# A change to a kernel

A Trainium2 kernel in raw Bass. Each change is traced through the code before it is run; then its result is given, and at the end why.

## The inputs

From the reference program:

~~~python
D_MODEL = 2048
BATCH = 1
SEQ = 256
DEPTH = 1
CHUNK = 64
WINDOW = 128
WINDOW_CHUNKS = WINDOW // CHUNK
ATTN_WIDTH = D_MODEL // 2
ATTN_HEAD_DIM = 64
ATTN_HEADS = ATTN_WIDTH // ATTN_HEAD_DIM
ATTN_KV_HEADS = max(1, ATTN_HEADS // 8)
ATTN_KV_WIDTH = ATTN_KV_HEADS * ATTN_HEAD_DIM
RET_WIDTH = D_MODEL - ATTN_WIDTH
RET_HEADS = 4
RET_HEAD_DIM = RET_WIDTH // RET_HEADS
D_MIX = ATTN_WIDTH + RET_WIDTH
D_FF = ((8 * D_MODEL // 3 + 255) // 256) * 256
ROPE_BASE = 10000.0
EPS = 1e-6
IN_SPLITS = (ATTN_WIDTH, ATTN_KV_WIDTH, ATTN_KV_WIDTH, RET_WIDTH, RET_WIDTH, RET_WIDTH, RET_WIDTH)
D_IN = sum(IN_SPLITS)
kernel_name = 'hybrid_swa_sink_retention_macaron'
_drawn_inputs = setup_inputs
def setup_inputs(seed: int = 0) -> dict:
    key = jax.random.key(seed)
    ks = jax.random.split(key, 16)
    def normal(k, shape, scale):
        return jax.random.normal(k, shape, jnp.float32) * scale
    return {
        'x': normal(ks[0], (BATCH, SEQ, D_MODEL), 1.0),
        'norm_ffn1_w': 1.0 + normal(ks[1], (DEPTH, D_MODEL), 0.02),
        'ffn1_w_gate': normal(ks[2], (DEPTH, D_MODEL, D_FF), D_MODEL ** -0.5),
        'ffn1_w_up': normal(ks[3], (DEPTH, D_MODEL, D_FF), D_MODEL ** -0.5),
        'ffn1_w_down': normal(ks[4], (DEPTH, D_FF, D_MODEL), D_FF ** -0.5),
        'norm_mix_w': 1.0 + normal(ks[5], (DEPTH, D_MODEL), 0.02),
        'w_in': normal(ks[6], (DEPTH, D_MODEL, D_IN), D_MODEL ** -0.5),
        'attn_sinks': normal(ks[7], (DEPTH, ATTN_HEADS), 1.0),
        'ret_gn_w': 1.0 + normal(ks[8], (DEPTH, RET_WIDTH), 0.02),
        'w_out': normal(ks[9], (DEPTH, D_MIX, D_MODEL), D_MIX ** -0.5),
        'norm_ffn2_w': 1.0 + normal(ks[10], (DEPTH, D_MODEL), 0.02),
        'ffn2_w_gate': normal(ks[11], (DEPTH, D_MODEL, D_FF), D_MODEL ** -0.5),
        'ffn2_w_up': normal(ks[12], (DEPTH, D_MODEL, D_FF), D_MODEL ** -0.5),
        'ffn2_w_down': normal(ks[13], (DEPTH, D_FF, D_MODEL), D_FF ** -0.5),
        'norm_final_w': 1.0 + normal(ks[14], (D_MODEL,), 0.02),
    }
def setup_inputs(seed=0):
    import zlib
    import numpy as np
    out = dict(_drawn_inputs(seed))
    spreads = {}
    factors = {'norm_ffn1_w': 5.322,
     'norm_mix_w': 3.399,
     'attn_sinks': 171.817,
     'ret_gn_w': 64.432,
     'norm_ffn2_w': 32.869,
     'norm_final_w': 21.64}
    for name, (base, spread) in spreads.items():
        noise = np.random.default_rng([zlib.crc32(name.encode()), seed]).standard_normal(out[name].shape)
        drawn = base * np.exp(spread * noise) if base else spread * noise
        out[name] = __import__('jax').numpy.asarray(drawn.astype(out[name].dtype))
    for name, factor in factors.items():
        out[name] = (out[name] * factor).astype(out[name].dtype)
    return out
~~~

## The kernel

This version passes the check below. Parts that the changes do not touch are left out, as marked.

~~~python
from contextlib import ExitStack
import numpy as np
import concourse.bass as bass
from concourse import mybir
P = 128
D = 2048
SEQ = 256
T = SEQ // P
KT = D // P
F = 5632
W = 512
NF = F // W
ND = D // W
D_IN = 5376
WI = 448
NI = D_IN // WI
CH = 64
HD = 64
KV = 2
QUAD = 4
NQ = 16 // QUAD
RH = 4
RD = 256
A_K, A_V, R_Q, R_V, R_G = 1024, 1152, 1280, 3328, 4352
EPS = 1e-6
RAW = 4
LEAD = 4
HALF = 2 * W
G_FFN = [0, 3 * NF + NI + 4]
G_IN = 3 * NF
G_OUT = G_IN + NI
HALVES = 8 * (G_FFN[1] + 3 * NF)
X_FFN = [2, 2 + 4 * NF + 8]
X_OUT = 2 + 4 * NF
FFN1, MIX, FFN2, FINAL = range(4)
PAIRS = KT // 2
LATE = 2
XT_PIECES = [(0, 2), (2, 4), (4, 8), (8, 12), (12, 16)]
XT_PIECE_OF_PAIR = [next(i for i, (a, b) in enumerate(XT_PIECES) if a <= 2 * p < b) for p in range(PAIRS)]
EARLY = 2
ALU = mybir.AluOpType
ACT = mybir.ActivationFunctionType
AX = mybir.AxisListType
F32 = mybir.dt.float32
F32R = mybir.dt.float32r
BF16 = mybir.dt.bfloat16
def build(nc, x_d, xT_d, norms_d, g1, u1, d1, w_in, sinks_d, gn_d, w_out, g2, u2, d2, fw_d, ident_d, cos_d, sin_d,
          decay_d, out_d):
    ffn_w = [(g1, u1, d1), (g2, u2, d2)]
    with ExitStack() as ctx:
        def sb(name, shape, dt=F32, stack=ctx):
            return stack.enter_context(nc.sbuf_tensor(name, shape, dt))
        def sem(name):
            return ctx.enter_context(nc.semaphore(name))
        ident = sb("ident", [P, P])
        norms = sb("norms", [P, 3, KT])
        gn_w = sb("gn_w", [P, 8])
        sinks = sb("sinks", [P, NQ * T * QUAD])
        neg_sinks = sb("neg_sinks", [P, NQ * T * QUAD])
        sq = sb("sq", [P, 4, T, ND])
        ms = sb("ms", [P, 4, T])
        ms_eps = sb("ms_eps", [P, 4, T])
        rstd = sb("rstd", [P, 4, T])
        minus_half = sb("minus_half", [P, T])
        lmax = sb("lmax", [P, T * QUAD])
        neg_m = sb("neg_m", [P, T * QUAD])
        sink_m = sb("sink_m", [P, T * QUAD])
        sink_e = sb("sink_e", [P, T * QUAD])
        den = sb("den", [P, T * QUAD])
        den2 = sb("den2", [P, T * QUAD])
        rden = sb("rden", [P, T * QUAD])
# ... lines 72 to 77 left out
        x = sb("x", [P, T, D])
        xT_hi = sb("xT_hi", [P, KT, SEQ], F32R)
        xT_lo = sb("xT_lo", [P, KT, SEQ], F32R)
        raw = sb("raw", [P, RAW, 4 * W])
        w_hi = sb("w_hi", [P, LEAD, 2, W], F32R)
# ... lines 83 to 88 left out
        with ExitStack() as ffn:
            hT_hi = sb("hT_hi", [P, 4, SEQ], F32R, ffn)
            hT_lo = sb("hT_lo", [P, 4, SEQ], F32R, ffn)
            sg = sb("sg", [P, T, W], F32, ffn)
            h = sb("h", [P, T, W], F32, ffn)
# ... lines 94 to 103 left out
        sb("off_line", [P, 32])
        attT_hi = sb("attT_hi", [P, KT // 2, SEQ], F32R)
        attT_lo = sb("attT_lo", [P, KT // 2, SEQ], F32R)
        last_hT_hi, last_hT_lo = attT_hi[:, 0:4, :], attT_lo[:, 0:4, :]
        rot_a = q_in[:].rearrange("p t (q c) -> p t q c", q=2)
        rot_b = qT_full[:, 0, :].rearrange("p (t q c) -> p t q c", t=T, q=2)
        rqT = probs[:].rearrange("p t h c -> p (t h c)")[:, 0:2 * SEQ].rearrange("p (k s) -> p k s", k=2)
        rkT = probs[:].rearrange("p t h c -> p (t h c)")[:, 2 * SEQ:4 * SEQ].rearrange("p (k s) -> p k s", k=2)
        scores = probsT[:, 0, 0:3 * P]
        y_raw = probsT[:, 1, :].rearrange("p (t c) -> p t c", t=T)
        y = att
        xT_raw = proj[:].rearrange("p t c -> p (t c)")[:, 0:KT * SEQ].rearrange("p (k s) -> p k s", k=KT)
        final_w = proj[:, 0, 0:D]
        normed = proj[:, :, D:2 * D]
        ps = ctx.enter_context(nc.psum_tensor("ps", [P, 8, W], F32))
        B_GATE, B_UP, B_DOWN = 0, 2, 4
# ... lines 120 to 140 left out
        h_ready = sem("h_ready")
        hT_turned = sem("hT_turned")
        hT_hi_ready = sem("hT_hi_ready")
        hT_lo_ready = sem("hT_lo_ready")
        x_added = sem("x_added")
# ... lines 146 to 193 left out
        def x_bank(norm, p):
            return (0, 1, 2, 3, 4, 5, 2, 3)[p]
        def f32(ap):
            return ap.bitcast(F32)
        def rot_view(half, head):
            qk = proj[:, :, R_Q:R_V].rearrange("p t (q h d) -> p t q h d", q=2, h=RH)
            return qk[:, :, :, head, half * (RD // 2):(half + 1) * (RD // 2)]
        @block.sync
        def _(sp):
            def load(g, s, src, width=W):
                if not (isinstance(g, int) and g == 0):
                    sp.wait_ge(lo_ready, 8 * g + 2 * s - 6)
                dst = raw[:, s, :].rearrange("p (k c) -> p k c", k=4)[:, :, 0:width]
                sp.dma_start(dst, src).then_inc(raw_loaded[s], 16)
            def rows(w, r0, c0, width=W):
                return w[bass.ds(r0, 4 * P), bass.ds(c0, width)].rearrange("(k p) c -> p k c", p=P)
            def load_ffn_in(f, g, i, loaded=0):
                for part in range(2):
                    for s in range(4):
                        if 4 * part + s >= loaded:
                            load(g + part, s, rows(ffn_w[f][part], 4 * P * s, i * W))
            def load_ffn_down(f, g, i):
                for s in range(4):
                    load(g, s, rows(ffn_w[f][2], i * W, s * W))
# ... lines 218 to 244 left out
            with sp.Fori(0, NI) as b:
                for s in range(4):
                    load(b + G_IN, s, rows(w_in, 4 * P * s, b * WI, WI), WI)
            for part in range(2):
                for n in range(ND):
                    for u in range(2):
                        s = 2 * (n % 2) + u
                        load(G_OUT + 2 * part + n // 2, s, rows(w_out, D // 2 * part + 4 * P * u, n * W))
            load_ffn(1)
            ov = out_d.rearrange("(t p) c -> p t c", p=P)
# ... lines 255 to 260 left out
        def _(pe):
            def half(g, k, a_hi, a_lo, kt, bank, first, last, width=W):
                pe.wait_ge(lo_ready, 8 * g + (k + 1))
                for j in range(2):
                    for t in range(T):
                        out = ps[:, bank + t, 0:width]
                        xh, xl = (a[:, kt + j, t * P:(t + 1) * P] for a in (a_hi, a_lo))
                        wh, wl = (w[:, k % LEAD, j, 0:width] for w in (w_hi, w_lo))
                        pe.matmul(out, xh, wh, start=first and j == 0, stop=False)
                        pe.matmul(out, xh, wl, start=False, stop=False)
                        mm = pe.matmul(out, xl, wh, start=False, stop=last and j == 1)
                mm.then_inc(half_used, 1)
            def early_half(k):
                pe.wait_ge(hi_ready, k + 1)
                pe.wait_ge(xT_hi_ready, k + 1)
                outs = [ps[:, B_GATE + t, :] for t in range(T)]
                for j in range(2):
                    for t in range(T):
                        pe.matmul(outs[t], xT_hi[:, 2 * k + j, t * P:(t + 1) * P], w_hi[:, k % LEAD, j, :],
                                  start=k == 0 and j == 0, stop=False)
                pe.wait_ge(lo_ready, k + 1)
                for j in range(2):
                    for t in range(T):
                        pe.matmul(outs[t], xT_hi[:, 2 * k + j, t * P:(t + 1) * P], w_lo[:, k % LEAD, j, :],
                                  start=False, stop=False)
                pe.wait_ge(xT_lo_ready, k + 1)
                for j in range(2):
                    for t in range(T):
                        mm = pe.matmul(outs[t], xT_lo[:, 2 * k + j, t * P:(t + 1) * P], w_hi[:, k % LEAD, j, :],
                                       start=False, stop=False)
                mm.then_inc(half_used, 1)
            def turn(bank, col, src):
                return pe.transpose(ps[0:src.shape[1], bank, col:col + P], src, ident[:])
            def turn_x(norm, p):
                n = p // 2
                if p % 2 == 0:
                    pe.wait_ge(x_added, {MIX: X_FFN[0] + 4 * (NF - 1), FFN2: X_OUT + 4}[norm] + n + 1)
                bank = x_bank(norm, p)
                if n == 3:
                    pe.wait_ge(xT_lo_ready, PAIRS * norm + p - 4 + 1)
                elif (norm, p) == (MIX, 0):
                    pe.wait_ge(silu_done, T * NF)
                elif (norm, p) == (MIX, 2):
                    pe.wait_ge(h_ready, T * NF)
                elif (norm, p) == (FFN2, 0):
                    pe.wait_ge(rkT_ready, RH)
                    pe.wait_ge(rqT_ready, RH)
                elif (norm, p) == (FFN2, 2):
                    pe.wait_ge(retT_lo_ready, RH)
                    pe.wait_ge(y_raw_ready, T * RH)
                for j in range(2):
                    for t in range(T):
                        kt = 2 * p + j
                        mm = turn(bank, j * SEQ + t * P, x[:, t, kt * P:(kt + 1) * P])
                mm.then_inc(xT_turned, 1)
            def wide(norm, g, bank, h_of=None):
                for k in range(8):
                    if norm == FFN1 and bank == B_GATE and k < EARLY:
                        early_half(k)
                        continue
                    if norm is not None and bank == B_GATE:
                        pe.wait_ge(xT_lo_ready, PAIRS * norm + k + 1)
                    half(g, k, xT_hi, xT_lo, 2 * k, bank, k == 0, k == 7)
                    if norm == FFN2 and bank == B_GATE and 2 <= k < 6:
                        turn_x(norm, k + 2)
                    if h_of is not None and k == 1:
                        turn_h(*h_of)
            def turn_h(f, i, bank=B_DOWN):
                c = NF * f + i
                pe.wait_ge(h_ready, 2 * c + 2)
                if bank == B_DOWN:
                    pe.wait_ge(x_added, 4 * i + (X_FFN[f] - 1))
                for b in range(2):
                    for j in range(2):
                        for t in range(T):
                            mm = turn(bank + b, j * SEQ + t * P, h[:, t, (2 * b + j) * P:(2 * b + j + 1) * P])
                    mm.then_inc(hT_turned, 1)
            def down(f, g, i, last=False):
                pe.wait_ge(hT_lo_ready, 2 * (NF * f + i) + 2)
                for n in range(ND):
                    if n > 0:
                        pe.wait_ge(x_added, 4 * i + (X_FFN[f] + n - 1))
                    for u in range(2):
                        half(g, 2 * n + u, hT_hi, hT_lo, 2 * u, B_DOWN + 2 * (n % 2), u == 0, u == 1)
                    if last and n == 1:
                        turn_h(f, NF - 1, B_GATE)
            def last_down(f, g):
                i = NF - 1
                pe.wait_ge(hT_lo_ready, 2 * (NF * f + i) + 2)
                for n in range(ND if f == 0 else ND - LATE):
                    pe.wait_ge(x_added, 4 * i + (X_FFN[f] + n - 1))
                    bank = B_DOWN + 2 * (n % 2)
                    for u in range(2):
                        half(g, 2 * n + u, last_hT_hi, last_hT_lo, 2 * u, bank, u == 0, u == 1)
                    if f == 0 and n in (1, 2):
                        turn_x(MIX, 2 * n - 2)
                        turn_x(MIX, 2 * n - 1)
                if f == 0:
                    for p in range(4, PAIRS):
                        turn_x(MIX, p)
                    return
                for t in range(T):
                    for n in range(ND - LATE, ND):
                        if t == 0:
                            pe.wait_ge(x_added, 4 * i + (X_FFN[f] + n - 1))
                        for kt in range(4):
                            if t == 0 and kt % 2 == 0:
                                pe.wait_ge(lo_ready, 8 * g + 2 * n + kt // 2 + 1)
                            out = ps[:, B_DOWN + 2 * (n % 2) + t, :]
                            wh, wl = (w[:, (2 * n + kt // 2) % LEAD, kt % 2, :] for w in (w_hi, w_lo))
                            xh, xl = (a[:, kt, t * P:(t + 1) * P] for a in (last_hT_hi, last_hT_lo))
                            pe.matmul(out, xh, wh, start=kt == 0, stop=False)
                            pe.matmul(out, xh, wl, start=False, stop=False)
                            mm = pe.matmul(out, xl, wh, start=False, stop=kt == 3)
                        mm.then_inc(last_done, 1)
            def ffn(f):
                norm = (FFN1, FFN2)[f]
                wide(norm, G_FFN[f], B_GATE)
                wide(norm, G_FFN[f] + 1, B_UP)
                if f == 0:
                    pe.wait_ge(ident_loaded, 16)
                def step(i, last=False):
                    g = 3 * i + (G_FFN[f] - 1)
                    pe.wait_ge(silu_done, 2 * i + T * NF * f)
                    wide(None, g, B_GATE, h_of=(f, i - 1))
                    pe.wait_ge(h_ready, 2 * i + T * NF * f)
                    wide(None, g + 1, B_UP)
                    down(f, g + 2, i - 1, last)
                with pe.Fori(1, NF - 1) as i:
                    step(i)
                step(NF - 1, last=True)
                last_down(f, G_FFN[f] + 3 * NF - 1)
            def logits(quad):
                pe.wait_ge(kT_ready, 3)
                pe.wait_ge(qT_ready, quad)
                pe.wait_ge(kT_in_ready, quad)
                for t in range(T):
                    for hh in range(QUAD):
                        for c in range(2):
                            n = CH if t == 0 and c == 0 else 2 * CH
                            mm = pe.matmul(ps[c * CH:(c + 1) * CH, B_DOWN + 2 + t, hh * P:hh * P + n],
                                           qT[:, t, hh * P + c * CH:hh * P + (c + 1) * CH],
                                           kT[:, t, c, 0:n], start=True, stop=True)
                mm.then_inc(logits_ready, 1)
            def weigh(quad):
                pe.wait_ge(probsT_a, quad)
                pe.wait_ge(probsT_b, quad)
                pe.wait_ge(v_in_ready, quad)
                for t in range(T):
                    for hh in range(QUAD):
                        for c in range(2):
                            col = (t * QUAD + hh) * HD
                            mm = pe.matmul(ps[c * CH:(c + 1) * CH, B_DOWN + 2, col:col + HD],
                                           probsT[:, t, hh * P + c * CH:hh * P + (c + 1) * CH],
                                           v[:, t, c, :], start=True, stop=True)
                mm.then_inc(pv_done, 1)
            def in_projection():
                def pair(i, quad=None):
                    for e in range(2):
                        pe.wait_ge(proj_ready, 2 * i + (e + 1))
                        for k in range(8):
                            if quad is None and e == 0:
                                pe.wait_ge(xT_lo_ready, PAIRS * MIX + k + 1)
                            if quad is not None and (e, k) == (0, 3):
                                pe.wait_ge(attT_lo_ready, quad)
                            half(2 * i + (G_IN + e), k, xT_hi, xT_lo, 2 * k, B_GATE + 2 * e, k == 0, k == 7, WI)
                            if quad is not None and (e, k) == (0, 1):
                                pe.wait_ge(kT_ready, 3)
                                pe.wait_ge(q_in_ready, quad)
                                for t in range(T):
                                    for hh in range(QUAD):
                                        mm = turn(B_DOWN + t, hh * P, q_in[:, t, hh * HD:(hh + 1) * HD])
                                mm.then_inc(q_turned, 1)
                            if quad is not None and (e, k) == (0, 3):
                                logits(quad)
                            if quad is not None and (e, k) == (1, 0):
                                pe.wait_ge(probs_ready, quad)
                                for t in range(T):
                                    for hh in range(QUAD):
                                        mm = turn(B_DOWN + t, hh * P, probs[:, t, hh, :])
                                mm.then_inc(probs_turned, 1)
                            if quad is not None and (e, k) == (1, 2):
                                weigh(quad)
                            if quad is not None and (e, k) == (1, 5):
                                pe.wait_ge(att_ready, quad)
                                for k2 in range(2):
                                    for t in range(T):
                                        mm = turn(B_DOWN + 3, k2 * SEQ + t * P, att[:, t, k2 * P:(k2 + 1) * P])
                                mm.then_inc(att_turned, 1)
                with pe.Fori(0, 2) as i:
                    pair(i)
                pe.wait_ge(proj_ready, 2 + 3)
                for g in range(KV):
                    for t in range(T):
                        mm = turn(B_DOWN, (g * T + t) * P, proj[:, t, A_K + g * HD:A_K + (g + 1) * HD])
                mm.then_inc(k_turned, 1)
                with pe.Fori(1, NQ + 1) as quad:
                    pair(quad + 1, quad)
            def retention_start(hd):
                pe.wait_ge(rot, 6 * (hd + 1))
                pe.wait_ge(proj_ready, 2 + NI)
                if hd:
                    pe.wait_ge(rqT_ready, hd)
                    pe.wait_ge(rkT_ready, hd)
                for qk in range(2):
                    for dt in range(2):
                        for t in range(T):
                            c0 = R_Q + qk * RH * RD + hd * RD + dt * P
                            mm = turn(B_GATE + qk, dt * SEQ + t * P, proj[:, t, c0:c0 + P])
                mm.then_inc(rqk_turned, 1)
            def retention_scores(hd):
                pe.wait_ge(rqT_ready, hd + 1)
                pe.wait_ge(rkT_ready, hd + 1)
                if hd:
                    pe.wait_ge(retT_lo_ready, hd)
                for m in range(T):
                    for dt in range(2):
                        mm = pe.matmul(ps[:, B_UP, 2 * P * m:2 * P * m + SEQ - m * P], rkT[:, dt, m * P:(m + 1) * P],
                                       rqT[:, dt, m * P:SEQ], start=dt == 0, stop=dt == 1)
                mm.then_inc(scores_done, 1)
            def retention_out(hd):
                pe.wait_ge(scores_ready, hd + 1)
                if hd:
                    pe.wait_ge(y_raw_ready, T * hd)
                for t in range(T):
                    for m in range(t + 1):
                        c0 = 2 * P * m + (t - m) * P
                        mm = pe.matmul(ps[:, B_UP + 1, t * RD:(t + 1) * RD], scores[:, c0:c0 + P],
                                       proj[:, m, R_V + hd * RD:R_V + (hd + 1) * RD], start=m == 0, stop=m == t)
                mm.then_inc(ret_done, 1)
            def retention_turn(hd):
                pe.wait_ge(y_ready, hd + 1)
                for k2 in range(2):
                    for t in range(T):
                        mm = turn(B_UP, k2 * SEQ + t * P, y[:, t, k2 * P:(k2 + 1) * P])
                mm.then_inc(y_turned, 1)
            def warm_up(products):
                for _ in range(products):
                    pe.matmul(ps[:, 0, :], junk[:, 0, 0:P], junk[:, 0, :], start=True, stop=True)
# ... lines 500 to 503 left out
            for q in range(32):
                n, k = q // 4 % ND, q % 4
                if q < 16:
                    if n == 0:
                        pe.wait_ge(attT_lo_ready, 1 + k + 1)
                    if n >= 2 and k == 0:
                        pe.wait_ge(x_added, X_OUT + n - 1)
                    half(G_OUT, q, attT_hi, attT_lo, 2 * k, B_DOWN + 2 * (n % 2), k == 0, k == 3)
                else:
                    if n == 0:
                        pe.wait_ge(retT_lo_ready, k + 1)
                    if k == 0:
                        pe.wait_ge(x_added, X_OUT + 4 + n - 1)
                    half(G_OUT, q, xT_hi, xT_lo, 8 + 2 * k, B_DOWN + 2 * (n % 2), k == 0, k == 3)
                if q < 16:
# ... lines 519 to 531 left out
        def _(act):
            def split(g, k, first=False):
                g, k = g + k // 8, k % 8
                s = k // 2
                if not first:
                    act.wait_ge(half_used, 8 * g + (k + 1 - LEAD))
                if first and k == 0:
                    act.wait_ge(first_half_loaded, 16)
                elif k % 2 == 0 or (first and k == 1):
                    act.wait_ge(raw_loaded[s], 16 * g + 16)
                dst = w_hi[:, k % LEAD, :, :].rearrange("p k c -> p (k c)")
                act.activation(dst, raw[:, s, (k % 2) * HALF:(k % 2 + 1) * HALF], ACT.Copy).then_inc(hi_ready, 1)
            def position(g, k):
                if not (isinstance(g, int) and 8 * g + k + LEAD >= HALVES):
                    split(g, k + LEAD)
            def xT(norm, p):
                if norm == FFN1:
                    act.wait_ge(xT_loaded[XT_PIECE_OF_PAIR[p]], 16)
                else:
                    act.wait_ge(xT_turned, PAIRS * (norm - MIX) + p + 1)
                for j in range(2):
                    kt = 2 * p + j
                    src = xT_raw[:, kt, :] if norm == FFN1 else ps[:, x_bank(norm, p), j * SEQ:(j + 1) * SEQ]
                    a = act.activation(xT_hi[:, kt, :], src, ACT.Copy, scale=norms[:, norm, kt:kt + 1])
                a.then_inc(xT_hi_ready, 1)
            def square(norm, n, t, count):
                if count > 1:
                    act.wait_ge(sq_ready, count - 1)
                act.activation(junk[:, count % 2, :], x[:, t, n * W:(n + 1) * W], ACT.Square,
                               accum_out=sq[:, norm, t, n:n + 1]).then_inc(sq_ready, 1)
            def squares(norm, n):
                if norm == FFN1:
                    act.wait_ge(x_loaded[n], 16)
                else:
                    act.wait_ge(x_added, {MIX: X_FFN[0] + 4 * (NF - 1), FFN2: X_OUT + 4,
                                          FINAL: X_FFN[1] + 4 * (NF - 1)}[norm] + n + 1)
                for t in range(T):
                    square(norm, n, t, T * (ND * norm + n) + t)
            def silu(f, g, i):
                act.wait_ge(half_used, 8 * g + 8)
                for t in range(T):
                    if not (isinstance(i, int) and f == 0):
                        act.wait_ge(h_ready, 2 * i + (T * NF * f + t - 1))
                    act.activation(sg[:, t, :], ps[:, B_GATE + t, :], ACT.Silu,
                                   scale=rstd[:, (FFN1, FFN2)[f], t:t + 1]).then_inc(silu_done, 1)
            def hT(f, i, dst=hT_hi, bank=B_DOWN):
                for b in range(2):
                    act.wait_ge(hT_turned, 2 * i + (T * NF * f + b + 1))
                    act.activation(dst[:, 2 * b:2 * b + 2, :].rearrange("p k s -> p (k s)"), ps[:, bank + b, :],
                                   ACT.Copy).then_inc(hT_hi_ready, 1)
            def ffn(f):
                g0 = G_FFN[f]
                norm = (FFN1, FFN2)[f]
                for k in range(16):
                    if 1 <= k < 5:
                        xT(norm, k + 3)
                    position(g0, k)
                    if f == 0 and 5 <= k < 9:
                        squares(norm, k - 5)
                    if f == 1 and 6 <= k < 8:
                        squares(norm, k - 4)
                    if k == (10 if f == 0 else 9):
                        act.wait_ge(rstd_ready, (FFN1, FFN2)[f] + 1)
                        silu(f, g0, 0)
                def step(i, last=False):
                    g = 3 * i + (g0 - 1)
                    for k in range(24):
                        position(g, k)
                        if k == 1:
                            hT(f, i - 1)
                        if k == 7:
                            silu(f, g, i)
                        if last and k == 19:
                            hT(f, i, last_hT_hi, B_GATE)
                with act.Fori(1, NF - 1) as i:
                    step(i)
                step(NF - 1, last=True)
                g = g0 + 3 * NF - 1
                for k in range(8):
                    position(g, k)
                    if f == 0:
                        if k in (3, 5):
                            xT(MIX, k - 3)
                            xT(MIX, k - 2)
                            squares(MIX, (k - 3) // 2)
                        if k == 7:
                            for p in range(4, PAIRS):
                                xT(MIX, p)
                            for n in (2, 3):
                                squares(MIX, n)
                    elif k in (2, 3):
                        squares(FINAL, k - 2)
            def proj_out(b, bank):
                act.wait_ge(half_used, 8 * b + (8 * G_IN + 8))
                for t in range(T):
                    a = act.activation(proj[:, t, bass.ds(b * WI, WI)], ps[:, bank + t, 0:WI], ACT.Copy,
                                       scale=rstd[:, MIX, t:t + 1])
                a.then_inc(proj_ready, 1)
            def in_pair(i, j=None):
                for k in range(16):
                    position(2 * i + G_IN, k)
                    if k == 7:
                        proj_out(2 * i, B_GATE)
                    if k == 15:
                        proj_out(2 * i + 1, B_UP)
                    if j is None:
                        continue
                    if k == 1:
                        act.wait_ge(q_turned, j + 1)
                        act.activation(qT.rearrange("p t c -> p (t c)"),
                                       ps[0:HD, B_DOWN:B_DOWN + 2, :].rearrange("p t c -> p (t c)"),
                                       ACT.Copy).then_inc(qT_ready, 1)
                    if k == 4:
                        act.wait_ge(neg_m_ready, j + 1)
                        for t in range(T):
                            for hh in range(QUAD):
                                c = t * QUAD + hh
                                a = act.activation(probs[:, t, hh, :], ps[:, B_DOWN + 2 + t, hh * P:(hh + 1) * P],
                                                   ACT.Exp, bias=neg_m[:, c:c + 1], scale=HD ** -0.5,
                                                   accum_out=den[:, c:c + 1])
# ... lines 652 to 654 left out
                    if k == 8:
                        act.wait_ge(probs_turned, j + 1)
                        act.activation(probsT[:, 0, :], ps[:, B_DOWN, :], ACT.Copy).then_inc(probsT_a, 1)
                    if k == 13:
                        act.wait_ge(att_turned, j + 1)
                        act.activation(attT_hi[:, bass.ds(2 * j, 2), :], ps[:, B_DOWN + 3, :].rearrange(
                            "p (k s) -> p k s", k=2), ACT.Copy).then_inc(attT_hi_ready, 1)
            act.dma_start(norms[:], norms_d).then_inc(norms_loaded, 16)
# ... lines 663 to 679 left out
            for q in range(32):
# ... lines 681 to 688 left out
                if q % 4 == 0 and q < 16:
                    hd = q // 4
                    act.wait_ge(rqk_turned, hd + 1)
                    act.activation(rqT.rearrange("p k s -> p (k s)"), ps[:, B_GATE, :],
                                   ACT.Copy).then_inc(rqT_ready, 1)
                    gate = proj[:, :, R_G + hd * RD:R_G + (hd + 1) * RD]
# ... lines 695 to 711 left out
            def scale_first(n):
                yb = normed[:, 0, n * W:(n + 1) * W]
                act.activation(yb, yb, ACT.Copy, scale=rstd[:, FINAL, 0:1]).then_inc(out_ready[0], 1)
            def late_square(t, i):
                act.wait_ge(x_final, LATE * t + i + 1)
                square(FINAL, ND - LATE + i, t, T * (ND * FINAL + ND - LATE) + LATE * t + i)
# ... lines 718 to 726 left out
        def _(dve):
            def split(g, k):
                g, k = g + k // 8, k % 8
                dve.wait_ge(hi_ready, 8 * g + (k + 1))
                flat = "p k c -> p (k c)"
                dve.tensor_tensor(w_lo[:, k % LEAD, :, :].rearrange(flat),
                                  raw[:, k // 2, (k % 2) * HALF:(k % 2 + 1) * HALF],
                                  f32(w_hi[:, k % LEAD, :, :].rearrange(flat)), ALU.subtract).then_inc(lo_ready, 1)
            def position(g, k):
                if not (isinstance(g, int) and 8 * g + k + LEAD >= HALVES):
                    split(g, k + LEAD)
            def xT(norm, p):
                dve.wait_ge(xT_hi_ready, PAIRS * norm + p + 1)
                for j in range(2):
                    kt = 2 * p + j
                    src = xT_raw[:, kt, :] if norm == FFN1 else ps[:, x_bank(norm, p), j * SEQ:(j + 1) * SEQ]
                    a = dve.scalar_tensor_tensor(out=xT_lo[:, kt, :], in0=src,
                                                 scalar=norms[:, norm, kt:kt + 1], in1=f32(xT_hi[:, kt, :]),
                                                 op0=ALU.mult, op1=ALU.subtract)
                a.then_inc(xT_lo_ready, 1)
            def mean_square(norm, t0=0, t1=T):
                done = T * ND * norm + (T * ND if norm != FINAL else T * (ND - LATE) + LATE * t1)
                dve.wait_ge(sq_ready, done)
                dve.tensor_reduce(ms[:, norm, t0:t1], sq[:, norm, t0:t1, :], AX.X, ALU.add).then_inc(ms_added, 1)
                dve.wait_ge(ms_added, norm + t0 + 1)
                dve.tensor_scalar(ms_eps[:, norm, t0:t1], ms[:, norm, t0:t1], 1.0 / D, EPS, ALU.mult,
                                  ALU.add).then_inc(ms_ready, 1)
            def gated(f, g, i):
                dve.wait_ge(half_used, 8 * g + 16)
                for t in range(T):
                    dve.wait_ge(silu_done, 2 * i + (T * NF * f + t + 1))
                    if not (isinstance(i, int) and f == 0) and t == 0:
                        dve.wait_ge(hT_turned, 2 * i + T * NF * f)
                    dve.scalar_tensor_tensor(out=h[:, t, :], in0=ps[:, B_UP + t, :],
                                             scalar=rstd[:, (FFN1, FFN2)[f], t:t + 1], in1=sg[:, t, :],
                                             op0=ALU.mult, op1=ALU.mult).then_inc(h_ready, 1)
            def hT(f, i, hi=hT_hi, lo=hT_lo, bank=B_DOWN):
                for b in range(2):
                    dve.wait_ge(hT_hi_ready, 2 * i + (T * NF * f + b + 1))
                    dve.tensor_tensor(lo[:, 2 * b:2 * b + 2, :].rearrange("p k s -> p (k s)"), ps[:, bank + b, :],
                                      f32(hi[:, 2 * b:2 * b + 2, :].rearrange("p k s -> p (k s)")),
                                      ALU.subtract).then_inc(hT_lo_ready, 1)
            def add(g, k, n, scale):
                dve.wait_ge(half_used, 8 * g + (k + 1))
                for t in range(T):
                    xb = x[:, t, n * W:(n + 1) * W]
                    a = dve.scalar_tensor_tensor(out=xb, in0=ps[:, B_DOWN + 2 * (n % 2) + t, :], scalar=scale,
                                                 in1=xb, op0=ALU.mult, op1=ALU.add)
                a.then_inc(x_added, 1)
            def ffn(f):
                g0 = G_FFN[f]
                for k in range(16):
                    if 1 <= k < 5:
                        xT((FFN1, FFN2)[f], k + 3)
                    position(g0, k)
                    if k == (9 if f == 0 else 8):
                        mean_square((FFN1, FFN2)[f])
                    if k == 15:
                        dve.wait_ge(rstd_ready, (FFN1, FFN2)[f] + 1)
                        gated(f, g0, 0)
                def step(i, last=False):
                    g = 3 * i + (g0 - 1)
                    for k in range(24):
                        position(g, k)
                        if k == 1:
                            hT(f, i - 1)
                        if k == 15:
                            gated(f, g, i)
                        if k >= 16 and k % 2:
                            add(g, k, (k - 16) // 2, 0.5)
                        if last and k == 19:
                            hT(f, i, last_hT_hi, last_hT_lo, B_GATE)
                with dve.Fori(1, NF - 1) as i:
                    step(i)
                step(NF - 1, last=True)
                g = g0 + 3 * NF - 1
                if f == 1:
                    dve.wait_ge(fw_loaded, 16)
                for k in range(8 if f == 0 else 2 * (ND - LATE)):
                    late = k == (7 if f == 0 else 3)
                    if not late:
                        position(g, k)
                    if k % 2:
                        add(g, k, k // 2, 0.5)
                    if late and f == 1:
                        position(g, k)
                    if f == 1 and k % 2:
                        for t in range(T):
                            weigh_final(t, k // 2)
                    if f == 0 and k in (3, 5):
                        xT(MIX, k - 3)
                        xT(MIX, k - 2)
                    if f == 0 and k == 7:
                        xT(MIX, 4)
                        xT(MIX, 5)
                        position(g, k)
                        xT(MIX, 6)
                        xT(MIX, 7)
                        mean_square(MIX)
            def weigh_final(t, n):
                cols = slice(n * W, (n + 1) * W)
                if t == 0 and n < ND - LATE:
                    dve.wait_ge(x_added, X_FFN[1] + 4 * (NF - 1) + n + 1)
                dve.tensor_tensor(normed[:, t, cols], x[:, t, cols], final_w[:, cols],
                                  ALU.mult).then_inc(x_weighted, 1)
            def in_pair(i, j=None):
                for k in range(16):
                    position(2 * i + G_IN, k)
                    if j is None:
                        continue
                    if k == 3:
                        dve.wait_ge(logits_ready, j + 1)
                        first = ps[0:CH, B_DOWN + 2, :].rearrange("p (h c) -> p h c", h=QUAD)
                        dve.memset(first[:, :, CH:2 * CH], -3.0e38).then_inc(soft, 1)
                        dve.wait_ge(soft, 4 * j + 1)
                        dve.tensor_reduce(lmax[:], ps[:, B_DOWN + 2:B_DOWN + 4, :].rearrange(
                            "p t (h c) -> p (t h) c", h=QUAD), AX.X, ALU.max).then_inc(soft, 1)
                        dve.wait_ge(soft, 4 * j + 2)
# ... lines 845 to 850 left out
                    if k == 8:
# ... lines 852 to 855 left out
                        dve.wait_ge(probs_turned, j + 1)
                        dve.tensor_copy(probsT[:, 1, :], ps[:, B_DOWN + 1, :]).then_inc(probsT_b, 1)
                    if k == 10:
                        dve.wait_ge(pv_done, j + 1)
                        dve.wait_ge(soft, 4 * j + 4)
                        dve.tensor_tensor(att[:].rearrange("p t (h d) -> p (t h) d", h=QUAD),
                                          ps[:, B_DOWN + 2, :].rearrange("p (h d) -> p h d", d=HD),
                                          rden[:].unsqueeze(2).to_broadcast([P, T * QUAD, HD]),
                                          ALU.mult).then_inc(att_ready, 1)
                    if k == 13:
                        dve.wait_ge(attT_hi_ready, j + 1)
                        dve.tensor_tensor(attT_lo[:, bass.ds(2 * j, 2), :],
                                          ps[:, B_DOWN + 3, :].rearrange("p (k s) -> p k s", k=2),
                                          f32(attT_hi[:, bass.ds(2 * j, 2), :]),
                                          ALU.subtract).then_inc(attT_lo_ready, 1)
# ... lines 871 to 879 left out
            dve.wait_ge(mix_consts, 16 * 5)
            dve.tensor_scalar(neg_sinks[:], sinks[:], -1.0, None, ALU.mult).then_inc(neg_sinks_ready, 1)
            with dve.Fori(0, 2) as i:
                in_pair(i)
# ... lines 884 to 892 left out
            for q in range(32):
# ... lines 894 to 905 left out
                if q % 4 == 0 and q < 16:
                    hd = q // 4
                    dve.wait_ge(rqk_turned, hd + 1)
                    dve.tensor_copy(rkT.rearrange("p k s -> p (k s)"), ps[:, B_GATE + 1, :]).then_inc(rkT_ready, 1)
                if q % 4 == 2 and q < 16:
                    hd = q // 4
# ... lines 912 to 946 left out
            for n in range(ND):
                yb = normed[:, 1, n * W:(n + 1) * W]
                dve.tensor_scalar(yb, yb, rstd[:, FINAL, 1:2], None, ALU.mult).then_inc(out_ready[1], 1)
        @block.gpsimd
        def _(pool):
            def rsqrt_of_norm(norm, t0=0, t1=T):
                pool.wait_ge(ms_ready, norm + t0 + 1)
                pool.tensor_tensor(rstd[:, norm, t0:t1], ms_eps[:, norm, t0:t1], minus_half[:, t0:t1],
                                   ALU.pow).then_inc(rstd_ready, 1)
# ... lines 956 to 987 left out
            def rsqrt_of_head(hd):
                pool.wait_ge(mv_ready, T * (hd + 1))
                pool.tensor_scalar(var_eps[:, hd, :], mv[:, hd, :, 1], EPS, None, ALU.add).then_inc(var_eps_ready, 1)
                pool.wait_ge(var_eps_ready, hd + 1)
                pool.tensor_tensor(gn_rstd[:, hd, :], var_eps[:, hd, :], minus_half[:], ALU.pow).then_inc(gn_ready, 1)
# ... lines 993 to 1023 left out
def constants():
    inv = np.float32(10000.0) ** (-np.arange(0, RD, 2, dtype=np.float32) / np.float32(RD))
    ang = np.arange(SEQ, dtype=np.float32)[:, None] * inv.astype(np.float32)[None, :]
    by_token = [f(ang).astype(np.float32).reshape(T, P, RD // 2).transpose(1, 0, 2) for f in (np.cos, np.sin)]
    log_gamma = np.log(1.0 - 2.0 ** (-5.0 - np.arange(RH, dtype=np.float64)))
    n = np.arange(SEQ)
    dist = n[None, :] - n[:, None]
    full = np.where(dist >= 0, np.exp(log_gamma[:, None, None] * np.maximum(dist, 0)), 0.0) * RD ** -0.5
    tiles = np.concatenate([full[:, 0:P, :], full[:, P:SEQ, P:SEQ]], axis=2)
    return {"ident": np.eye(P, dtype=np.float32), "cos": by_token[0], "sin": by_token[1],
            "decay": tiles.transpose(1, 0, 2).astype(np.float32)}
def kernel(**inputs):
# ... lines 1036 to 1038 left out
    def by_feature(w, n):
        return w.reshape(n, P).T
# ... lines 1041 to 1055 left out
    for name, arr in arrays.items():
        arr = np.ascontiguousarray(arr)
        feed[f"in_{name}"] = arr
        args.append(nc.dram_tensor(f"in_{name}", arr.shape, mybir.dt.from_np(arr.dtype), kind="ExternalInput").ap())
    out = nc.dram_tensor("out", (SEQ, D), F32, kind="ExternalOutput").ap()
# ... lines 1061 to 1064 left out
~~~

## The check

Each version is built for the chip and then run in the instruction-level simulator with its race detector on. The run must end, and the outputs must be finite and agree with the reference within bounds. A version can fail by a data race, a semaphore race, a deadlock, NaN or inf, wrong values, a read of memory that it has not written, or a refusal by the build. The simulator fills memory that was never written with NaN and refuses most reads of bytes that still belong to an earlier tile.

## Change 1, to the kernel above

~~~diff
--- before.py
+++ after.py
@@ -35,6 +35,8 @@
 FFN1, MIX, FFN2, FINAL = range(4)
 PAIRS = KT // 2
 LATE = 2
+SQ = 32
+TURNED = 8
 XT_PIECES = [(0, 2), (2, 4), (4, 8), (8, 12), (12, 16)]
 XT_PIECE_OF_PAIR = [next(i for i, (a, b) in enumerate(XT_PIECES) if a <= 2 * p < b) for p in range(PAIRS)]
 EARLY = 2
@@ -313,7 +315,7 @@
                         kt = 2 * p + j
                         mm = turn(bank, j * SEQ + t * P, x[:, t, kt * P:(kt + 1) * P])
                 mm.then_inc(xT_turned, 1)
-            def wide(norm, g, bank, h_of=None):
+            def wide(norm, g, bank):
                 for k in range(8):
                     if norm == FFN1 and bank == B_GATE and k < EARLY:
                         early_half(k)
@@ -323,17 +325,12 @@
                     half(g, k, xT_hi, xT_lo, 2 * k, bank, k == 0, k == 7)
                     if norm == FFN2 and bank == B_GATE and 2 <= k < 6:
                         turn_x(norm, k + 2)
-                    if h_of is not None and k == 1:
-                        turn_h(*h_of)
-            def turn_h(f, i, bank=B_DOWN):
-                c = NF * f + i
-                pe.wait_ge(h_ready, 2 * c + 2)
-                if bank == B_DOWN:
-                    pe.wait_ge(x_added, 4 * i + (X_FFN[f] - 1))
+            def turn_last_h(f):
+                pe.wait_ge(h_ready, 2 * (NF * f + NF - 1) + 2)
                 for b in range(2):
                     for j in range(2):
                         for t in range(T):
-                            mm = turn(bank + b, j * SEQ + t * P, h[:, t, (2 * b + j) * P:(2 * b + j + 1) * P])
+                            mm = turn(B_GATE + b, j * SEQ + t * P, h[:, t, (2 * b + j) * P:(2 * b + j + 1) * P])
                     mm.then_inc(hT_turned, 1)
             def down(f, g, i, last=False):
                 pe.wait_ge(hT_lo_ready, 2 * (NF * f + i) + 2)
@@ -343,7 +340,7 @@
                     for u in range(2):
                         half(g, 2 * n + u, hT_hi, hT_lo, 2 * u, B_DOWN + 2 * (n % 2), u == 0, u == 1)
                     if last and n == 1:
-                        turn_h(f, NF - 1, B_GATE)
+                        turn_last_h(f)
             def last_down(f, g):
                 i = NF - 1
                 pe.wait_ge(hT_lo_ready, 2 * (NF * f + i) + 2)
@@ -382,7 +379,7 @@
                 def step(i, last=False):
                     g = 3 * i + (G_FFN[f] - 1)
                     pe.wait_ge(silu_done, 2 * i + T * NF * f)
-                    wide(None, g, B_GATE, h_of=(f, i - 1))
+                    wide(None, g, B_GATE)
                     pe.wait_ge(h_ready, 2 * i + T * NF * f)
                     wide(None, g + 1, B_UP)
                     down(f, g + 2, i - 1, last)
@@ -597,10 +594,10 @@
                     g = 3 * i + (g0 - 1)
                     for k in range(24):
                         position(g, k)
-                        if k == 1:
-                            hT(f, i - 1)
                         if k == 7:
                             silu(f, g, i)
+                        if k == TURNED + 1:
+                            hT(f, i - 1)
                         if last and k == 19:
                             hT(f, i, last_hT_hi, B_GATE)
                 with act.Fori(1, NF - 1) as i:
@@ -760,6 +757,19 @@
                     dve.scalar_tensor_tensor(out=h[:, t, :], in0=ps[:, B_UP + t, :],
                                              scalar=rstd[:, (FFN1, FFN2)[f], t:t + 1], in1=sg[:, t, :],
                                              op0=ALU.mult, op1=ALU.mult).then_inc(h_ready, 1)
+            def turn_h(f, i, part):
+                if part == 0:
+                    dve.wait_ge(h_ready, 2 * i + (T * NF * f + 2))
+                    dve.wait_ge(x_added, 4 * i + (X_FFN[f] + 3))
+                for src in (2 * (part % 2), 2 * (part % 2) + 1):
+                    dst = part // 2
+                    out = ps[dst * SQ:(dst + 1) * SQ, B_DOWN:B_DOWN + 2, :].rearrange(
+                        "p b (j t c) -> p t (b j) c", j=2, t=T)[:, :, :, src * SQ:(src + 1) * SQ]
+                    blocks = h[src * SQ:(src + 1) * SQ, :, :].rearrange(
+                        "p t (k c) -> p t k c", k=4)[:, :, :, dst * SQ:(dst + 1) * SQ]
+                    m = dve.transpose(out, blocks)
+                if part == TURNED - 1:
+                    m.then_inc(hT_turned, 2)
             def hT(f, i, hi=hT_hi, lo=hT_lo, bank=B_DOWN):
                 for b in range(2):
                     dve.wait_ge(hT_hi_ready, 2 * i + (T * NF * f + b + 1))
@@ -788,7 +798,9 @@
                     g = 3 * i + (g0 - 1)
                     for k in range(24):
                         position(g, k)
-                        if k == 1:
+                        if k < TURNED:
+                            turn_h(f, i - 1, k)
+                        if k == TURNED + 1:
                             hT(f, i - 1)
                         if k == 15:
                             gated(f, g, i)
~~~

### Trace

1. The diff, hunk by hunk.
 - Constants `SQ = 32` and `TURNED = 8`.
 - PE `wide` loses `h_of` and its call to `turn_h` after k == 1.
 - PE `turn_h` becomes `turn_last_h(f)`: banks B_GATE and B_GATE+1 only, waits on `h_ready`, increments `hT_turned` twice. The wait on `x_added` goes away with the B_DOWN case.
 - `down` calls `turn_last_h`; `step` calls `wide` without `h_of`.
 - ACT `step`: `hT(f, i - 1)` moves from k == 1 to k == 9, after `silu` at k == 7.
 - DVE gains `turn_h(f, i, part)`: waits on `h_ready` and `x_added`, 2 transposes per part from `h` (SBUF) into banks 4 and 5 (PSUM), `hT_turned` by 2 at part 7.
 - DVE `step`: `turn_h(f, i - 1, k)` for k in 0..7, `hT` moves from k == 1 to k == 9.

2. Does the block transpose put the same values in the same places? The old code put `h[p, t, (2b+j)*128 + c]` at partition c, bank 4+b, column `j*256 + t*128 + p`. The new output view splits a bank into j, t, c (2 x 2 x 128). The steps are b 512, j 256, t 128, so `(b j)` merges to 4 steps of 256. Output shape is [32, 2, 4, 32], and so is the shape of `blocks`. With k = 2b+j, a 32x32 block goes from partitions 32*src, columns 32*dst to partitions 32*dst, columns 32*src. That is the old mapping.

3. Are all 16 block pairs covered? Part 0: dst 0, src 0 and 1. Part 1: dst 0, src 2 and 3. Part 3: dst 1, src 2 and 3. Part 7: dst 3, src 2 and 3. All 16 pairs occur once.

4. Legality. The operands are fp32, so PSUM writes are whole 4-byte words, as the Trainium skill's PSUM page requires of VectorE. There is one input, from SBUF, and every start partition is a multiple of 32. The skill's VectorE page describes 32x32 blocks and lists SBUF as the path's destination; it does not say that a PSUM destination is refused. Partition steps come from dim 0 only. A little doubt about the builder stays.

5. `hT_turned` counts. Through step i the DVE adds 2, where the PE added 1 per bank twice. In step i, ACT `hT(f, i-1)` waits for `2*(i-1) + 22f + b + 1`; after the DVE increment the count is `2*i + 22f`, which meets both values of b. `gated(f, g, i)` waits for `2*i + 22f` at k == 15 (except in FFN1's last step, where `i` is a Python int and the wait is left out), after part 7 at k == 7 on the same queue. The last turn on the PE adds 2 after `h_ready` reaches 22 + 22f, behind the last `gated`, so the two incrementers are ordered. The counts close.

6. The `h_ready` wait in DVE `turn_h`. Called with i-1, it asks for `2*(i-1) + 22f + 2 = 2*i + 22f`. For f = 0, i = 1 that is 2: the two increments of `gated(f, g0, 0)` at k == 15 of the prologue. For i = 5 it is 10, for i = 10 it is 20. All come from earlier DVE instructions, so this wait closes.

7. The `x_added` wait: does `4 * i + (X_FFN[f] + 3)` fit its argument? The call is `turn_h(f, i - 1, k)`, so inside the function i is already one less than the step number. The removed PE function also received `i - 1`, and waited for `4 * i + (X_FFN[f] - 1)`.
 - f = 0, step 1: the old wait was 4*0 + 1 = 1; the new one is 4*0 + 2 + 3 = 5.
 - f = 0, step 5: the old wait was 4*4 + 1 = 17; the new one is 16 + 5 = 21.
 - f = 0, step 10: old 37, new 41.

 The constant is larger by 4, one whole down projection.

8. What is `x_added` when the DVE reaches step 1, k == 0? The increments printed are in `add`, 1 each, on the DVE. The start value must be read from the waits. After the last down of FFN1, `turn_x` and `squares` need chunk n and wait for `X_FFN[0] + 4*(NF-1) + n + 1`. With four adds per down, this marks chunk n of down 10 exactly when the count begins at X_FFN[0] = 2. `down` for i = 0, n = 1 waits for 2 and n = 2 for 3, which agrees with a base of 2. The instruction that gives these 2 is not printed. A base of 5 would let `squares(MIX, 0)` pass three adds early, so the passing code rules it out.

9. Who could bring the count from 2 to 5? In step 1 the adds of down 0 stand at `if k >= 16 and k % 2`, thus at k = 17, 19, 21 and 23. The DVE is stopped at k == 0 of that same step, in part 0. The prologue of `ffn(0)` contains `xT`, `position`, `mean_square` and `gated`, with no `add`. The fifth count would be the add of n = 2 at k == 21, later on this same in-order queue. The wait is for an increment that lies behind it.

10. Could the PE help from outside? `down` for i = 0 starts with `hT_lo_ready >= 2`, made by DVE `hT` at k == 9, also behind the stopped wait. ACT `hT` at k == 9 waits for `hT_turned >= 1`, which only part 7 of the stopped sequence gives. The PE also runs out of `lo_ready`, since the DVE's `position` stops after k == 0. The SP's loads wait on `lo_ready` as well. Every queue stands still, on any schedule. This is the first trip of the first loop, so no later trip is reached.

11. The remaining places.
 - ACT `hT` after `silu`: `silu` at k == 7 needs only `half_used` for the gate product and the older `h_ready`; no new cycle comes from this move.
 - Bank hazard: `down` with n = 0 has no own `x_added` wait, but `hT_lo_ready` follows both reads of banks 4 and 5, so that order would hold.
 - `h` overwritten by `gated` at k == 15: the wait on `hT_turned` covers the 16 reads; in FFN1's last step, where `gated` has no such wait, DVE `hT`'s wait on `hT_hi_ready` at k == 9, behind ACT's wait on `hT_turned`, covers them.
 - The transposes read `h` after `h_ready` on the same engine, so the stale same-engine read that the skill's VectorE page warns of is closed.

12. Forecast. The certain fault is DVE `turn_h`'s wait for 5 on `x_added` in step 1, with the count at 2 and the missing adds queued behind the wait. It is met before any new transpose runs. A refusal of the PSUM transpose by the build is only a small possibility. The run should stop in deadlock.

Verdict before the run: it deadlocks (chance of passing: 3 in 100).

### Result

The version deadlocked.

~~~text
DeadlockException: Deadlock detected!
simulate(): machine quiescent with 35 timeline(s) still parked — deadlock:
  core 0 I-132: parked on SemWait { wait: SyncWait { sync_type: semaphore, id: 120, ant_name: Some("lo_ready"), wait_mode: sem_ge_reg, wait_value: None, wait_reg: Some("SP_tmp_129") }, receive_overhead_ns: 0 }
  core 0 I-3909: parked on SemWait { wait: SyncWait { sync_type: semaphore, id: 121, ant_name: Some("half_used"), wait_mode: sem_ge_reg, wait_value: None, wait_reg: Some("Activation_tmp_3906") }, receive_overhead_ns: 8 }
  core 0 I-5073: parked on SemWait { wait: SyncWait { sync_type: semaphore, id: 135, ant_name: Some("x_added"), wait_mode: sem_ge_reg, wait_value: None, wait_reg: Some("DVE_tmp_5070") }, receive_overhead_ns: 7 }
  core 0 I-6180: parked on SemWait { wait: SyncWait { sync_type: semaphore, id: 127, ant_name: Some("ms_ready"), wait_mode: sem_ge_imm, wait_value: Some(2), wait_reg: None }, receive_overhead_ns: 35 }
  core 0 I-728: parked on SemWait { wait: SyncWait { sync_type: semaphore, id: 120, ant_name: Some("lo_ready"), wait_mode: sem_ge_reg, wait_value: None, wait_reg: Some("PE_tmp_725") }, receive_overhead_ns: 29 }
[cut]
~~~

## Trying a fix

Steps 7 to 10 found this fault. The parked I-5073 is the DVE's register wait on x_added, value not printed; lo_ready (SP, PE) and half_used (Activation) follow from it. The list is cut. The bound must name the preceding down projection, so X_FFN[f] + 3 becomes X_FFN[f] - 1.

~~~diff
--- before.py
+++ after.py
@@ -761,5 +761,5 @@
                 if part == 0:
                     dve.wait_ge(h_ready, 2 * i + (T * NF * f + 2))
-                    dve.wait_ge(x_added, 4 * i + (X_FFN[f] + 3))
+                    dve.wait_ge(x_added, 4 * i + (X_FFN[f] - 1))
                 for src in (2 * (part % 2), 2 * (part % 2) + 1):
                     dst = part // 2
~~~

At step 1 of FFN1 the wait asks for 1 with the count at 2; each later step asks for the n = 2 add of the preceding down projection, which last read banks 4 and 5 and lies earlier on the DVE queue. The hT_turned and h_ready counts close as before. What remains is the first run of the new transposes: their PSUM output, four-dimensional patterns and increment of 2 are untested, a moderate risk. Chance of passing: 82 in 100.

The patched version passed the check.

The run confirms the smaller bound. In step 1 of FFN2 there is no preceding down projection of that FFN: the bound is 53, which by the printed waits is the second n = 2 add of the output projection, again out of banks 4 and 5. With it the moved transposes, their PSUM output and the increment of 2 pass the build, the race detector and the value check; the patched version was not run on a chip. The patch cures the fault and gives up no part of the change: the Vector queue still makes the turns. No hunk of the change was run alone, and the printed lines show no other place to mend.

## Why change 1 failed

The deciding rule is in the code: an in-order queue cannot wait for its own later increment. The Trainium skill's PSUM page calls VectorE's queue strict FIFO, so a chip would hang too (not run).

Before the change the wait stood on the PE's queue, apart from the adds, and its `X_FFN[f] - 1` asked only for counts that do not depend on the turns behind it. The raised bound is the fault, not the move alone: on the PE's queue a wait for 5 would also stand before the `down` that the missing adds need. That bound still covers the last add out of banks 4 and 5.

The trace in hindsight. Steps 7 to 9 decided it, and they hold. Step 8 rested on left-out lines for the first two increments and drew the base of 2 soundly from the printed waits. Step 4's doubt about a PSUM destination is settled for the builder and simulator: the patched version keeps those transposes. For a chip, that stays not run.

To carry over. When a wait moves to another queue or its bound changes, count which of the awaited increments can come without anything behind the wait, starting with the first trip and with the argument's own index put in. On the queue that makes the increments, these are the ones that precede the wait.
